# A change to a kernel

A Trainium2 kernel in raw Bass. Each change is traced through the code before it is run; then its result is given, and at the end why.

## The inputs

From the reference program:

~~~python
D_MODEL = 1024
BATCH = 1
SEQ = 512
DEPTH = 2
DEC_BATCH = 8
DEC_SEQ = 4
PAST_LEN = 4096
PAGE_SIZE = 128
N_A_LAYERS = DEPTH // 2
N_B_LAYERS = DEPTH - N_A_LAYERS
CONV_WIDTH = 31
D_FF = 4 * D_MODEL
N_HEADS = 8
QK_NOPE_DIM = 128
QK_ROPE_DIM = 64
V_HEAD_DIM = 128
Q_LORA = 768
KV_LORA = 256
ROPE_BASE = 10000.0
Q_BLOCK = 128
RMS_EPS = 1e-6
LN_EPS = 1e-5
ATTN_SCALE = (QK_NOPE_DIM + QK_ROPE_DIM) ** -0.5
kernel_name = 'yoco_conformer_conv_mla_decoder_step'
_drawn_inputs = setup_inputs
def setup_inputs(seed: int = 0) -> dict:
    key = jax.random.key(seed)
    ks = iter(jax.random.split(key, 40))
    f32 = jnp.float32
    n_pages = PAST_LEN // PAGE_SIZE
    n_used = DEC_BATCH * n_pages
    n_phys = (n_used * 5) // 4
    def nrm(shape, scale):
        return jax.random.normal(next(ks), shape, f32) * scale
    def gain(shape):
        return 1.0 + nrm(shape, 0.05)
    na, nbl = N_A_LAYERS, N_B_LAYERS
    d = D_MODEL
    page_table = jax.random.permutation(next(ks), n_phys)[:n_used].reshape(DEC_BATCH, n_pages).astype(jnp.int32)
    return {
        'x_prompt': nrm((BATCH, SEQ, d), 1.0),
        'x_sample': nrm((DEC_BATCH, DEC_SEQ, d), 1.0),
        'state_conv': nrm((na, DEC_BATCH, CONV_WIDTH - 1, d), 0.5),
        'cache_ckv': nrm((n_phys, PAGE_SIZE, KV_LORA), 1.0),
        'cache_kpe': nrm((n_phys, PAGE_SIZE, QK_ROPE_DIM), 1.0),
        'page_table': page_table,
        'g_mix': gain((DEPTH, d)),
        'g_ffn': gain((DEPTH, d)),
        'w_up': nrm((DEPTH, d, D_FF), d ** -0.5),
        'w_down': nrm((DEPTH, D_FF, d), 0.5 * D_FF ** -0.5),
        'w_pw1': nrm((na, d, 2 * d), d ** -0.5),
        'b_pw1': nrm((na, 2 * d), 0.02),
        'w_dw': nrm((na, CONV_WIDTH, d), CONV_WIDTH ** -0.5),
        'b_dw': nrm((na, d), 0.02),
        'g_cln': gain((na, d)),
        'b_cln': nrm((na, d), 0.02),
        'w_pw2': nrm((na, d, d), d ** -0.5),
        'b_pw2': nrm((na, d), 0.02),
        'g_kv_in': gain((d,)),
        'w_dkv': nrm((d, KV_LORA), d ** -0.5),
        'g_ckv': gain((KV_LORA,)),
        'w_kr': nrm((d, QK_ROPE_DIM), d ** -0.5),
        'w_uk': nrm((KV_LORA, N_HEADS, QK_NOPE_DIM), KV_LORA ** -0.5),
        'w_uv': nrm((KV_LORA, N_HEADS, V_HEAD_DIM), KV_LORA ** -0.5),
        'w_dq': nrm((nbl, d, Q_LORA), d ** -0.5),
        'g_q': gain((nbl, Q_LORA)),
        'w_uq': nrm((nbl, Q_LORA, N_HEADS * QK_NOPE_DIM), Q_LORA ** -0.5),
        'w_qr': nrm((nbl, Q_LORA, N_HEADS * QK_ROPE_DIM), Q_LORA ** -0.5),
        'w_o': nrm((nbl, N_HEADS * V_HEAD_DIM, d), (N_HEADS * V_HEAD_DIM) ** -0.5),
        'g_final': gain((d,)),
    }
def setup_inputs(seed=0):
    import zlib
    import numpy as np
    out = dict(_drawn_inputs(seed))
    spreads = {}
    factors = {'cache_ckv': 2.77,
     'cache_kpe': 5.254,
     'b_pw1': 2.716,
     'b_cln': 4.382,
     'b_pw2': 2.711,
     'g_q': 8.0}
    for name, (base, spread) in spreads.items():
        noise = np.random.default_rng([zlib.crc32(name.encode()), seed]).standard_normal(out[name].shape)
        drawn = base * np.exp(spread * noise) if base else spread * noise
        out[name] = __import__('jax').numpy.asarray(drawn.astype(out[name].dtype))
    for name, factor in factors.items():
        out[name] = (out[name] * factor).astype(out[name].dtype)
    return out
~~~

## The kernel

This version passes the check below. Parts that the changes do not touch are left out, as marked.

~~~python
from contextlib import ExitStack
import concourse.bass as bass
import numpy as np
from concourse import mybir
F32 = mybir.dt.float32
F32R = mybir.dt.float32r
I32 = mybir.dt.int32
ALU = mybir.AluOpType
ACT = mybir.ActivationFunctionType
AX = mybir.AxisListType
P = 128
D = 1024
DC = D // P
NP = 512
NB, NT = 8, 4
NS = NB * NT
T = NP + NS
HALF = T // 2
KH = DC // 2
FACTORS = 7
PAIR = FACTORS + 4
FF = 4096
FB = FF // D
PAIRS = (FB - 1) * DC // 2
# ... lines 25 to 38 left out
QL, KL = 768, 256
QC, KC = QL // P, KL // P
# ... lines 41 to 44 left out
CPS = PAST // CK
# ... lines 46 to 48 left out
SETS = 4
SK = CK // 2
NSC = NCH // 2
SPB = CPS // 2
# ... lines 53 to 58 left out
VEC, at = {}, 0
# ... lines 60 to 64 left out
NVEC = at
CON, at = {}, 0
for name, n in (("ident", P), ("ones", P), ("mask", NP), ("maskn", 2 * NS), ("ident4", SB)):
    CON[name] = at
    at += n
NCON = at
class Seq:
    def __init__(self, eng, sem, lag=0, n=0):
        self.eng, self.sem, self.n = eng, sem, n - lag
# ... lines 74 to 135 left out
        x.after = None if held[x.place] is None else max(held[x.place:x.place + wide] + [units[u - 1].after or 0])
# ... lines 137 to 148 left out
def decoder_program(nc, xT, hist, vecs, diags, cons, rope_tab, rows0, page_table, cache_ckv, cache_kpe, w_pw1, w_pw2, w_up, w_down,
# ... lines 150 to 160 left out
    LU = [m + DC for m in ML]
    LD = [m + PAIRS * PAIR for m in LU]
# ... lines 163 to 165 left out
    with ExitStack() as ctx:
        def sb(name, shape, dt=F32, to=ctx):
            return to.enter_context(nc.sbuf_tensor(name, shape, dt))
        def sem(name):
            return ctx.enter_context(nc.semaphore(name))
# ... lines 171 to 176 left out
        wh, wl = sb("wh", [P, 2, D], F32R), sb("wl", [P, 2, D], F32R)
        t0, t1 = sb("t0", [P, T]), sb("t1", [P, T])
        sq = sb("sq", [P, 2, T])
        acc = sb("acc", [P, T])
        rstd = sb("rstd", [P, T])
        vec, con = sb("vec", [P, NVEC]), sb("con", [P, NCON])
        qs = sb("qs", [P, KC + 2, NB, NS])
        eps = sb("eps", [P, 3])
# ... lines 185 to 194 left out
        ps = ctx.enter_context(nc.psum_tensor("ps", [P, 8, 512], F32))
# ... lines 196 to 259 left out
        yo = sb("yo", [P, DC, T], F32, last_mem)
# ... lines 261 to 271 left out
        sq_src, sq_out, sq_used = sem("sq_src"), sem("sq_out"), sem("sq_used")
# ... lines 273 to 282 left out
        y_in = sem("y_in")
# ... lines 284 to 294 left out
        kp_mm, kp_out = sem("kp_mm"), sem("kp_out")
        ko_mm, ko_out = sem("ko_mm"), sem("ko_out")
        n_mm, n_max, n_exp, n_pt, n_out = (sem(n) for n in ("n_mm", "n_max", "n_exp", "n_pt", "n_out"))
        zeros = sem("zeros")
        e_in, e_diff, e_exp, e_wn, e_fold, e_mm, e_out = (
# ... lines 300 to 306 stand in the diff
        ident4 = con[:, CON["ident4"]:CON["ident4"] + SB]
# ... lines 308 to 313 stand in the diff
            m = j % CB
            return nat[:, m - 2, :] if 2 <= m < CB - 1 else (nat0, nat1, nat6)[min(m, 2)][:, :]
        def rotaries(j):
            m = j % CB
            return kp[:, m - 2, :] if 2 <= m < CB - 1 else (kp0, kp1, kp6)[min(m, 2)][:, :]
        mask_new = con[:, CON["maskn"]:CON["maskn"] + 2 * NS].rearrange("p (a b) -> p a b", a=2)
        def halves(ap):
            return ap.rearrange("p (a b) -> p a b", a=2)
        def bank_of(u):
            return 4 if u == 2 else 2 * (units[u].out % 2)
        def acc_of(u):
            return ps[:, bank_of(u):bank_of(u) + 2, 0:HALF]
        TA, TB = slice(0, HALF), slice(HALF, T)
# ... lines 327 to 329 left out
        act_of = ((mh, ml), (mh2, ml2))
# ... lines 331 to 344 left out
        blocks5 = [slice(j * P, (j + 1) * P) for j in range(4)] + [slice(T - P, T)]
        RSTD = ps[:, 4:6, :].rearrange("p a b -> p (a b)")[:, 0:T]
# ... lines 347 to 350 left out
        TOFF = [0, 4 * P, 7 * P, 9 * P]
        TW = [4 * P, 3 * P, 2 * P, P]
# ... lines 353 to 355 left out
        qns = acc[:, 0:NH * NS].rearrange("p (h s) -> p h s", s=NS)
        def weight(w, u):
            un = units[u]
            at = un.place * KH * P
            return w[:, :, :].rearrange("p a b -> p (a b)")[:, at:at + un.nk * un.m].rearrange("p (c m) -> p c m", c=un.nk)
        def weight_raw(u):
# ... lines 362 to 366 left out
            if un.kind == "sum":
                return wsum[:, un.c, :, :]
            b = blocks[un.block]
            if b["name"] == "pw1":
                return raw[:, un.block % 2, :].rearrange("p (j c m) -> p j c m", j=2, c=DC)[:, un.col // P, :, :]
            place = raw[:, un.block % 2, 0:b["k"] * b["cols"]].rearrange("p (c m) -> p c m", c=b["k"])
            return place[:, un.k0:un.k0 + un.nk, un.col:un.col + P]
        def pair_raw(layer, q):
# ... lines 375 to 381 stand in the diff
        UV = [[at_u["uv", n, a] for a in range(2)] for n in range(NH // 2)]
        block = ctx.enter_context(nc.Block())
        @block.sync
        def _(sp):
            def place_of(n):
                b = blocks[n]
                return raw[:, n % 2, 0:b["k"] * b["cols"]].rearrange("p (c m) -> p c m", c=b["k"])
            def load(n):
                b, name, i = blocks[n], blocks[n]["name"], blocks[n]["n"]
                if n >= 2:
                    sp.wait_ge(w_lo, blocks[n - 2]["last"] + 1)
                    un = units[blocks[n - 2]["last"]]
                    if un.kind == "part":
                        sp.wait_ge(w_sum_dve, 2 * un.n + 2)
                        sp.wait_ge(w_sum_pool, 2 * un.n + 2)
                if name == "pw1":
                    sp.dma_start(raw[:, n % 2, :], w_pw1[i]).then_inc(w_in[n % 2], 16)
# ... lines 399 to 413 left out
            def shift(c):
                sp.wait_ge(u_out, 2 * c + 1)
                if c >= SLOTS:
                    sp.wait_ge(conv_mm, c - SLOTS + 1)
                n = GROUPS * pe_steps(c)
                for s in range(GROUPS):
                    for g in range(GROUPS if c < DC - 1 else GROUPS // 2):
                        to, of = moved(c, s, g)
                        sp.dma_start(to, of).then_inc(shift_in[c % SLOTS], 16)
                sp.dma_start(diag[:, c % SLOTS, 0:n, :], diags[c, :, 0:n, :]).then_inc(shift_in[c % SLOTS], 16)
            def first_block(j):
                at = slice(units[j].col * DC, (units[j].col + P) * DC)
                sp.dma_start(raw[:, 0, at], w_pw1[0, :, at]).then_inc((w_first, w_in[0])[j], 16)
            def load_x(i):
                sp.dma_start(x[:, 2 * i:2 * i + 2, :], xT[:, 2 * i:2 * i + 2, :]).then_inc(s_x[i], 16)
            sp.dma_start(vec[:, 0:VEC["w_dw"]], vecs[:, 0:VEC["w_dw"]]).then_inc(s_vec, 16)
# ... lines 430 to 434 left out
            sp.dma_start(con[:, :], cons).then_inc(s_con, 16)
            load(1)
            sp.dma_start(exs[:, :, :, :], hist).then_inc(s_hist, 16)
            sp.dma_start(vec[:, VEC["w_dw"]:NVEC], vecs[:, VEC["w_dw"]:NVEC]).then_inc(s_wdw, 16)
            sp.dma_start(pt[:, :], page_table).then_inc(s_idx, 16)
            sp.dma_start(r0[:, :], rows0).then_inc(s_idx, 16)
            for n in range(2, MB[0] + FB * DC - 2):
                if 3 <= n < DC + 3:
                    shift(n - 3)
                if n == units[U_PW2].block + 3:
                    sp.wait_ge(state_out, 2)
                    sp.dma_start(o_convp, sc[:, :, :]).then_inc(s_out, 16)
                    sp.dma_start(o_convs, ss_[:, :, :, :]).then_inc(s_out, 16)
                load(n)
            sp.wait_ge(s_out, 32)
            sp.wait_ge(mm, LD[0] - 4)
            sp.dma_start(rope[:, :, :], rope_tab).then_inc(s_att, 16)
            sp.dma_start(wuk[:, :, :, :], w_uk.rearrange("(c p) h d -> p c h d", p=P)).then_inc(s_att, 16)
            load(MB[0] + FB * DC - 2)
            sp.dma_start(wuv[:, :, :, :], w_uv.rearrange("(c p) h v -> p c h v", p=P)).then_inc(s_att, 16)
            sp.dma_start(wukT[:, :, :], w_ukT).then_inc(s_att, 16)
            load(MB[0] + FB * DC - 1)
            for n in range(MB[0] + FB * DC, units[U_WO].block):
                if blocks[n]["name"] == "qr" and blocks[n]["n"] == 0:
                    sp.wait_ge(src, FB * DC + 3)
                    sp.dma_start(o_ckv, kv[:, 0:KC, :]).then_inc(s_out, 16)
                    sp.dma_start(o_kpe, kv[0:ROPE, KC, :]).then_inc(s_out, 16)
# ... lines 462 to 471 stand in the diff
            def low(u):
                pool.wait_ge(w_hi, u + 1)
                pf.tensor_tensor(weight(wl, u), weight_raw(u), f32(weight(wh, u)), ALU.subtract).then_inc(w_lo, 1)
            def third_sum(layer, q):
                n = MB[layer] + DC // 2 + 2 * q
# ... lines 477 to 510 left out
            for k in range(CPS):
                pf.tensor_scalar(rows[:, :, k], pt[:, :], float(PAGE // RPC), None, ALU.mult).then_inc(pool_at, 1)
            pool.wait_ge(pool_at, CPS)
            for b in range(NB):
                pf.tensor_tensor(rows[:, b, :], rows[:, b, :], r0[:, :], ALU.add).then_inc(pool_at, 1)
# ... lines 516 to 527 left out
            def gather(j):
                if j >= CB:
                    pool.wait_ge(ko_mm, 1 + (j - CB) // 2 + 1)
                at = rows[:, j // CPS, j % CPS:j % CPS + 1]
# ... lines 532 to 560 left out
        def _(act):
            af = nc.scalar
# ... lines 563 to 565 left out
            def load_roots():
                af.activation(eps[:, 2:3], eps[:, 0:1], ACT.Sqrt).then_inc(act_at, 1)
                own()
            def high(u):
# ... lines 570 to 583 left out
                af.activation(weight(wh, u), weight_raw(u), ACT.Copy).then_inc(w_hi, 1)
# ... lines 585 to 587 left out
            def split_hi(dst, a, scale=1.0):
                af.activation(dst, a, ACT.Copy, scale=scale).then_inc(hi, 1)
            nsq = [0]
            def square(a):
                lo_sq()
                af.activation(sq[:, nsq[0] % 2, :], a, ACT.Square).then_inc(sq_out, 1)
                nsq[0] += 1
            def root_of(dim, e=0, to=None):
                root_in()
                af.activation(halves(to or rstd[:, :]), SUMS, ACT.Sqrt, bias=eps[:, e:e + 1],
                              scale=1.0 / dim).then_inc(root, 1)
            def rotate(u):
                for k in range(4):
# ... lines 601 to 603 left out
                    af.activation(t1[to, :] if copied else halves(t1[to, :]), a, ACT.Copy).then_inc(rot, 1)
# ... lines 605 to 737 left out
            for part in (slice(0, 64), slice(64, P)):
                at = slice(0, 2) if part.start == 0 else slice(2, 4)
                split_hi(kr[part, at, :], kv[part, KC, 0:NP].unsqueeze(1).to_broadcast([64, 2, NP]))
            af.activation(k_new[:, :, :], kv[:, :, NP:T], ACT.Copy).then_inc(kcopy, 1)
# ... lines 742 to 751 left out
            def rotary_samples(n):
# ... lines 753 to 755 left out
                for e in range(2):
                    for half in range(2):
                        af.activation(
                            qs[64 * half:64 * half + 64, KC + half, :, NT * (2 * n + e):NT * (2 * n + e + 1)],
                            t0[64 * e:64 * e + 64, NP:T].rearrange("p (b t) -> p b t", t=NT),
                            ACT.Copy).then_inc(kcopy, 1)
# ... lines 762 to 766 left out
            def keys_high(h):
                ahead(UK[h])
                act.wait_ge(mm, UK[h] + 1)
                af.activation(knh[:, :], ps[:, 2 * (UK[h] % 2), :], ACT.Copy).then_inc(k_hi, 1)
            def values_high(n, a):
# ... lines 772 to 774 left out
                af.activation(vv[:, n % 2, 0, 2 * a:2 * a + 2, :].rearrange("p a b -> p (a b)"),
                              ps[:, 2 * (u % 2), :], ACT.Copy).then_inc(v_hi, 1)
            max_, pt_, pv_ = Seq(act, sc_max), Seq(act, pt_mm), Seq(act, pv_mm)
            def queries_s():
                act.wait_ge(qa_mm, 1)
                for c in range(KC):
                    af.activation(qs[:, c, :, :].rearrange("p b (h t) -> p h b t", t=NT),
                                  ps[:, 3, c * NH * NS:(c + 1) * NH * NS].rearrange("p (h b t) -> p h b t", h=NH, t=NT), ACT.Copy).then_inc(kcopy, 1)
            def keys(i, groups):
                if i >= NSC:
                    return
                for g in groups:
                    act.wait_ge(kt_mm, 10 * i + g + 1)
                    af.activation(kt[:, ORDER[g], :], keys_at(10 * i + g), ACT.Copy).then_inc(kt_act, 1)
# ... lines 789 to 798 left out
            af.activation(v_new[:, :], ps[0:NS, 5, 0:KL], ACT.Copy).then_inc(kcopy, 1)
            root_in()
            af.activation(rstd[:, 0:4 + NS], ps[:, 6, 0:4 + NS], ACT.Sqrt, bias=eps[:, 0:1], scale=1.0 / QL).then_inc(root, 1)
# ... lines 802 to 806 left out
            for h in range(NH):
# ... lines 808 to 812 left out
                if h == 0:
                    act.wait_ge(s_out, 64)
                if h == NH - 1:
                    queries_s()
                for g in range(3):
                    pt_()
                    af.activation(pth[:, TGROUPS[g]], ps[:, 4 + g, 0:TGROUPS[g].stop - TGROUPS[g].start], ACT.Copy).then_inc(pt_hi, 1)
# ... lines 820 to 828 left out
                af.activation(mh[:, h, 0:NP], ps[:, 7, :], ACT.Copy).then_inc(pv_hi, 1)
                if h + 1 < NH and (h + 1) % 2 == 0:
                    rotary_samples((h + 1) // 2)
            def weights_out(b):
                act.wait_ge(e_diff, b + 1)
                af.activation(e_w[:, :, :], e_d[:, :, :], ACT.Exp, scale=SCALE).then_inc(e_exp, 1)
            def folded_out(b):
                act.wait_ge(e_mm, b + 1)
                af.activation(os_[:, :, :, NT * b:NT * b + NT].rearrange("p c h t -> p (c h) t"),
                              FOLDED.rearrange("p (a t) -> p a t", t=NT), ACT.Copy).then_inc(e_out, 1)
            def probs_out(i):
                act.wait_ge(kp_mm, i + 1)
                af.activation(pts[:, :, :].rearrange("p a b -> p (a b)"), ps[:, 5, :], ACT.Copy).then_inc(kp_out, 1)
            act.wait_ge(n_max, 2)
            for n in range(2):
                af.activation(sn[:, n, :], sn[:, n, :], ACT.Exp, bias=nmxn[:, n:n + 1], scale=SCALE,
# ... lines 845 to 847 left out
            af.activation(pn[:, :, :].rearrange("p a b -> p (a b)"), ps[0:NS, 5, 0:2 * P], ACT.Copy).then_inc(n_out, 1)
            keys(0, (8,))
            for i in range(NSC):
                act.wait_ge(ks_max, i + 1)
                af.activation(ss[:, :], ps[:, 3 + i % 2, :], ACT.Exp, bias=nmx[:, i % SETS:i % SETS + 1], scale=SCALE,
# ... lines 853 to 857 left out
                if i % SPB == SPB - 1:
                    weights_out(i // SPB)
            folded_out(NB - 1)
            act.wait_ge(s_mm, 1)
            af.activation(mh[:, :, NP:T], ps[:, 5, 0:NH * NS].rearrange("p (h s) -> p h s", s=NS), ACT.Copy).then_inc(s_hi, 1)
# ... lines 863 to 876 stand in the diff
            hi_, sq_, root_, own = Seq(dve, hi), Seq(dve, sq_out), Seq(dve, root), Seq(dve, dve_at)
            nsq = [0]
            def link(ins):
                ins.then_inc(dve_at, 1)
                own()
            nlo = [0]
            def low(dst, a, high, scale=None):
                nlo[0] += 1
                hi_()
                if scale is None:
                    df.tensor_tensor(dst, a, f32(high), ALU.subtract).then_inc(lo, 1)
                else:
                    df.scalar_tensor_tensor(dst, a, scale, f32(high), ALU.mult, ALU.subtract).then_inc(lo, 1)
            def low_done():
                dve.wait_ge(lo, nlo[0])
            def add_square(begin):
                sq_()
                a = sq[:, nsq[0] % 2, :]
                if begin:
                    df.tensor_copy(acc[:, :], a).then_inc(sq_used, 1)
                else:
                    df.tensor_tensor(acc[:, :], acc[:, :], a, ALU.add).then_inc(sq_used, 1)
                nsq[0] += 1
                dve.wait_ge(sq_used, nsq[0])
            def reciprocal(to=None):
                root_()
                r = to or rstd[:, :]
                link(df.reciprocal(r, r))
            def scaled(u, dst):
                dve.wait_ge(mm, u + 1)
                df.tensor_tensor(halves(dst), acc_of(u), halves(rstd[:, :]), ALU.mult).then_inc(freed, 1)
                dve.wait_ge(freed, units[u].done)
            df.memset(eps[:, 0:1], RMS_EPS).then_inc(setup, 1)
            df.memset(eps[:, 1:2], LN_EPS).then_inc(setup, 1)
# ... lines 911 to 917 left out
            df.tensor_tensor(weight(wl, 1), weight_raw(1), f32(weight(wh, 1)), ALU.subtract).then_inc(w_lo, 1)
# ... lines 919 to 924 left out
            def gates(c):
                dve.wait_ge(mm, 2 * c + 1)
                df.tensor_tensor(halves(t1[:, :]), acc_of(2 * c), halves(rstd[:, :]), ALU.mult).then_inc(gate_in, 1)
                dve.wait_ge(gate_in, c + 1)
                dve.sem_inc(freed, 1)
            def gated(c):
# ... lines 931 to 934 left out
                df.scalar_tensor_tensor(halves(ext[:, c, HIST:]), a, V("b_pw1", c), halves(t1[:, :]), ALU.add, ALU.mult).then_inc(u_out, 1)
                df.scalar_tensor_tensor(exs[:, c, :, HIST:], a[:, 1, HALF - NS:HALF].rearrange("p (b t) -> p b t", t=NT), V("b_pw1", c),
                                        t1[:, NP:T].rearrange("p (b t) -> p b t", t=NT), ALU.add, ALU.mult).then_inc(u_out, 1)
                dve.wait_ge(u_out, 2 * c + 2)
                dve.sem_inc(freed, 1)
            def sample_taps(c):
                w = vec[:, VEC["w_dw"] + c * TAPS:VEC["w_dw"] + (c + 1) * TAPS].unsqueeze(1).to_broadcast([P, NB, TAPS])
                for t in range(NT):
                    df.tensor_tensor(tap[:, :, t, :], exs[:, c, :, t:t + TAPS], w, ALU.mult).then_inc(dve_at, 1)
# ... lines 944 to 954 left out
            def finish(c):
                dve.wait_ge(conv_mm, c + 1)
                df.tensor_tensor(v[:, c, 0:NP], v[:, c, 0:NP], ps[:, conv_bank(c), :], ALU.add).then_inc(conv_used, 1)
                dve.wait_ge(conv_used, c + 1)
            def psum_taps(c):
# ... lines 960 to 963 left out
                df.scalar_tensor_tensor(v[:, c, 0:NP], ext[:, c, TAPS - 1:TAPS - 1 + NP], V("w_dw", c * TAPS + TAPS - 1), dst,
                                        ALU.mult, ALU.add).then_inc(conv_used, 1)
# ... lines 966 to 971 left out
            def square_to(total, begin):
                sq_()
                a = sq[:, nsq[0] % 2, :]
                if begin:
                    df.tensor_copy(total, a).then_inc(sq_used, 1)
                else:
                    df.tensor_tensor(total, total, a, ALU.add).then_inc(sq_used, 1)
                nsq[0] += 1
                dve.wait_ge(sq_used, nsq[0])
            def statistics(c):
# ... lines 982 to 986 left out
                for k in STAT_AFTER[c]:
                    df.scalar_tensor_tensor(halves(v[:, k, :]), halves(v[:, k, :]), V("b_dw", k), SUMS, ALU.add, ALU.subtract).then_inc(sq_src, 1)
# ... lines 989 to 1014 left out
            df.scalar_tensor_tensor(v[:, k, :], v[:, k, :], V("b_dw", k), mean[:, :], ALU.add, ALU.subtract).then_inc(sq_src, 1)
# ... lines 1016 to 1022 left out
            df.scalar_tensor_tensor(v[:, DC - 1, 0:NP], ps[:, conv_bank(DC - 1), :], V("b_dw", DC - 1), mean[:, 0:NP],
                                    ALU.add, ALU.subtract).then_inc(sq_src, 1)
# ... lines 1025 to 1063 left out
            def relu(dst, a, scale, sem_=None):
                ins = df.scalar_tensor_tensor(dst, a, 0.0, scale, ALU.max, ALU.mult)
# ... lines 1066 to 1191 left out
            def first_rotary():
# ... lines 1193 to 1201 left out
                df.tensor_tensor(t0[:, :], t0[:, :], t1[:, :], ALU.add).then_inc(src, 1)
                dve.wait_ge(src, FB * DC + 4)
# ... lines 1204 to 1207 left out
            def rotary_turn(n):
# ... lines 1209 to 1212 left out
                df.tensor_tensor(halves(t0[:, :]), acc_of(u), halves(cos), ALU.mult).then_inc(cos_out, 1)
                dve.wait_ge(rot, nrot[0])
                df.tensor_tensor(t1[:, :], t1[:, :], sin, ALU.mult).then_inc(freed, 1)
                dve.wait_ge(freed, units[u].done)
                dve.wait_ge(cos_out, n + 1)
                df.tensor_tensor(t0[:, :], t0[:, :], t1[:, :], ALU.add).then_inc(src, 1)
                dve.wait_ge(src, FB * DC + 4 + n)
            def rotary_split(n):
                hi_(2)
                nlo[0] += 2
                df.tensor_tensor(xh[64:P, QC, 0:NP], t0[0:64, 0:NP], f32(xh[0:64, QC, 0:NP]), ALU.subtract).then_inc(lo, 1)
                df.tensor_tensor(xl[0:64, QC, 0:NP], t0[64:P, 0:NP], f32(xl[64:P, QC, 0:NP]), ALU.subtract).then_inc(lo, 1)
            def rotary_samples(n):
                df.tensor_tensor(t0[:, NP:T], t0[:, NP:T], RS, ALU.mult).then_inc(rq_out, 1)
            def project(h):
# ... lines 1228 to 1230 left out
                df.tensor_tensor(qns[:, h, :], ps[:, 2 * (u % 2) + 1, HALF - NS:HALF], RS, ALU.mult).then_inc(freed, 1)
# ... lines 1232 to 1248 left out
            def softmax():
                for i in (3, 2, 1, 0):
                    sc_()
                    df.tensor_tensor_reduce(out=prob(i), in0=ps[:, SBANK[i], 0:P * (i + 1)], in1=mask_prompt(i), scale=NSC_Q[:, i:i + 1], scalar=BIG,
                                            op0=ALU.add, op1=ALU.min, accum_out=stat[:, 0, i:i + 1]).then_inc(sc_max, 1)
            def normed():
                exp_(4)
                link(df.reciprocal(stat[:, 2, :], stat[:, 1, :]))
                for i in (3, 2, 1, 0):
                    df.tensor_scalar(prob(i), prob(i), stat[:, 2, i:i + 1], None, ALU.mult).then_inc(pr_out, 1)
# ... lines 1259 to 1289 left out
            def collect(b):
# ... lines 1291 to 1293 left out
                at, g = SPB * (b % 2), NS * (b % SETS)
                for s in range(SETS):
                    df.tensor_copy(e_g[:, s, :, :], st[NS * s:NS * (s + 1), at:at + SPB, :]).then_inc(e_in, 1)
                df.tensor_copy(e_g[:, SETS, 0, :], stn[g:g + NS, b // SETS, :]).then_inc(e_in, 1)
            def folds(b):
# ... lines 1299 to 1301 left out
                for s in range(SETS):
                    df.tensor_tensor(fold_w[NS * s:NS * (s + 1), b % 2, :, :], ident32.unsqueeze(1).to_broadcast([NS, SPB, NS]),
                                     wn[:, s, :].unsqueeze(2).to_broadcast([NS, SPB, NS]), ALU.mult).then_inc(e_fold, 1)
                g = b % SETS
                df.tensor_scalar(fold_new[NS * g:NS * (g + 1), g, :], ident32, wn[:, SETS, 0:1], None, ALU.mult).then_inc(e_fold, 1)
            def weights(b):
# ... lines 1308 to 1316 left out
                df.tensor_scalar(wn[:, :, :], e_w[:, :, :], e_m[:, 2:3], None, ALU.mult).then_inc(e_wn, 1)
# ... lines 1318 to 1325 left out
            df.tensor_scalar(nmxn[:, :], stn[:, :, 0], -SCALE, None, ALU.mult).then_inc(n_max, 2)
            keys(0, (3, 5, 7, 9))
            for i in range(NSC):
                dve.wait_ge(ks_mm, i + 1)
                m = st[:, i % SETS, 0:1]
                link(df.tensor_reduce(m, ps[:, 3 + i % 2, :], AX.X, ALU.max))
                df.tensor_scalar(nmx[:, i % SETS:i % SETS + 1], m, -SCALE, None, ALU.mult).then_inc(ks_max, 1)
# ... lines 1333 to 1342 left out
                    folds(i // SPB - 1)
            folds(NB - 1)
            values_out(NSC - 1)
            dve.wait_ge(s_hi, 1)
            df.tensor_tensor(ml[:, :, NP:T], ps[:, 5, 0:NH * NS].rearrange("p (h s) -> p h s", s=NS), f32(mh[:, :, NP:T]), ALU.subtract).then_inc(s_lo, 1)
# ... lines 1348 to 1369 stand in the diff
            lo_, root_ = Seq(pe, lo), Seq(pe, root, 1)
            nsum = [0]
            def begin(u):
                pe.wait_ge(w_lo, u + 1)
                if units[u].out > 2:
                    pe.wait_ge(freed, units[u].out - 1)
            def product(u, ah, al, fresh=False, cols=None, norm_at=None, early_at=None):
                begin(u)
                hw, lw = weight(wh, u), weight(wl, u)
                nk = units[u].nk
                cols = cols or [(h, slice(h * HALF, (h + 1) * HALF), HALF) for h in range(2)]
                for k in range(nk):
# ... lines 1382 to 1386 left out
                    if k == early_at:
                        pe.wait_ge(half_sum, 1)
                        total(early_ones[:, :], acc).then_inc(half_mm, 1)
                    for n, (w, a) in enumerate(((hw, ah), (hw, al), (lw, ah))):
# ... lines 1391 to 1394 left out
            def sums():
                nsum[0] += 1
                pe.wait_ge(sq_used, sum(NORMS[:nsum[0]]))
# ... lines 1398 to 1401 left out
            def query_sums():
                nsum[0] += 1
                pe.wait_ge(sq_used, sum(NORMS[:nsum[0]]))
# ... lines 1405 to 1407 left out
                tf.matmul(ps[:, 6, 4:4 + NS], ones, acc[:, NP:T], start=True, stop=True).then_inc(sum_mm, 1)
# ... lines 1409 to 1460 left out
            def mean_part(a, begin, end):
                for h in range(2):
                    m = tf.matmul(ps[:, 6 + h, 0:HALF], invd[:, :], a[:, h * HALF:(h + 1) * HALF], start=begin, stop=end)
                return m
            def small_part(bank, at, a):
                for j, b in enumerate(blocks5):
                    m = tf.matmul(ps[:, bank, at + 2 * j:at + 2 * j + 1], a[:, b], invd[:, 0:1], start=True, stop=True)
                return m
            pe.wait_ge(stat_in, 1)
            small_part(5, 0, acc)
            small_part(5, 1, acc2).then_inc(small_mm, 1)
            mean_part(acc, True, False)
            pe.wait_ge(sq_src, DC)
            small_part(4, 0, v[:, DC - 1, :])
            pe.wait_ge(sq_out, 2 * DC)
            small_part(4, 1, sq[:, (2 * DC - 1) % 2, :]).then_inc(small_mm, 1)
            mean_part(v[:, DC - 1, :], False, True).then_inc(mean_mm, 1)
            nsum[0] += 1
            pe.sem_inc(sum_mm, 1)
            pe.wait_ge(rs_out, 1)
            for j in range(5):
                at = slice(0, P) if j < 4 else slice(P - NS, P)
# ... lines 1483 to 1490 stand in the diff
            def factor(u, i, ah, al, part):
                pe.wait_ge(w_lo, u + i + 1)
                hw, lw = weight(wh, u + i), weight(wl, u + i)
                for k in range(KH):
                    for n, (w, a) in enumerate(((hw, ah), (hw, al), (lw, ah))):
                        m = tf.matmul(factor_out(u, i), w[:, k, :], part(a, k), start=(k == 0 and n == 0), stop=(k == KH - 1 and n == 2))
                m.then_inc(mm, 1)
            def down_half(u, ah, al):
# ... lines 1499 to 1502 left out
                hw, lw = weight(wh, u), weight(wl, u)
                for k in range(KH):
                    for n, (w, a) in enumerate(((hw, ah), (hw, al), (lw, ah))):
                        for h in range(2):
                            m = tf.matmul(acc_of(u)[:, h, :], w[:, k, :], a[:, k0 + k, h * HALF:(h + 1) * HALF],
                                          start=(k0 == 0 and k == 0 and n == 0), stop=(k0 > 0 and k == KH - 1 and n == 2))
                m.then_inc(mm, 1)
            def mlp(layer, ah, al):
                product(ML[layer], ah, al, True)
# ... lines 1512 to 1518 left out
                for q in range(PAIRS):
# ... lines 1520 to 1523 left out
                    factor(u, 0, ah, al, b11)
# ... lines 1525 to 1527 left out
                    factor(u, 2, ah, al, b21)
# ... lines 1529 to 1531 left out
                    factor(u, 5, ah, al, b22)
                    factor(u, 6, th, tl, tokens(T3))
                    pe.wait_ge(u_copy, g + 1)
                    pe.wait_ge(u_first, g + 1)
                    for j in range(2):
                        for e in range(2):
                            if q % (DC // 2) == 0 and j == 0:
                                lo_(KH)
# ... lines 1540 to 1546 stand in the diff
            sums()
            product(U_KV + 1, xh, xl)
            product(U_KR, xh, xl)
            product(U_DQ, mh, ml)
            sums()
            for c in range(1, QC):
                product(U_DQ + c, mh, ml)
            whole = [(0, slice(0, NP), NP)]
            def keys_product(h):
                product(UK[h], kh, kl, cols=whole)
            def values_product(n, a):
                u = UV[n][a]
                begin(u)
                hw, lw = weight(wh, u), weight(wl, u)
                for j in (2 * a, 2 * a + 1):
                    out = ps[:, 2 * (u % 2), (j % 2) * 2 * P:(j % 2 + 1) * 2 * P]
                    for c in range(KC):
                        for m_, (k, w) in enumerate(((kh, hw), (kh, lw), (kl, hw))):
                            m = tf.matmul(out, k[:, c, j * P:(j + 1) * P], w[:, c, :], start=(c == 0 and m_ == 0), stop=(c == KC - 1 and m_ == 2))
                m.then_inc(mm, 1)
            def scores(h):
# ... lines 1568 to 1570 left out
                for i in (3, 2, 1, 0):
# ... lines 1572 to 1580 left out
                    tf.matmul(out, qr, kr[:, 2 - e, 0:n], start=False, stop=True).then_inc(sc_mm, 1)
            def turned(h):
                pe.wait_ge(pr_out, 4 * h + 4)
                for j in range(4):
                    for i in range(j, 4):
                        at = (3 * P if j == 3 else 0) + (i - j) * P
                        at = at - P if j == 3 else at
# ... lines 1588 to 1591 left out
            def outputs(h):
                pe.wait_ge(freed, units[UV[h // 2][1]].done)
                for j in range(4):
                    if j < 3:
                        pe.wait_ge(pt_lo, 3 * h + j + 1)
                    at = slice(TOFF[j], TOFF[j] + TW[j])
                    out = ps[:, 7, j * P:NP]
                    vh, vl = (vv[:, (h // 2) % 2, k, j, (h % 2) * P:(h % 2 + 1) * P] for k in range(2))
                    tf.matmul(out, vh, pth[:, at], start=(j == 0), stop=False)
                    tf.matmul(out, vh, ptl[:, at], start=False, stop=False)
                    m = tf.matmul(out, vl, pth[:, at], start=False, stop=(j == 3))
                m.then_inc(pv_mm, 1)
# ... lines 1604 to 1748 left out
            for h in range(NH):
                for k in range(KC):
                    m = tf.matmul(ps[:, 5, h * NS:(h + 1) * NS], wuv[:, k, h, :], os_[:, k, h, :], start=(k == 0), stop=(k == KC - 1))
            m.then_inc(s_mm, 1)
            out_first(U_WO + 1, range(DC))
            pe.wait_ge(s_lo, 1)
            for c in range(2):
                out_second(U_WO + c)
# ... lines 1757 to 1776 stand in the diff
    import concourse.bacc as bacc
    from concourse.bass_utils import run_bass_kernel_spmd as run_kernel
    n = np.asarray
    features = lambda a: n(a).reshape(-1, P).T
    tokens = np.concatenate([n(x_prompt)[0], n(x_sample).reshape(NS, D)], 0)
    vecs = np.concatenate(
        [features(a) for a in (n(g_mix)[0], n(g_ffn)[0], g_kv_in, n(g_mix)[1], n(g_ffn)[1], g_final, n(b_pw1)[0],
# ... lines 1784 to 1793 left out
    cons = np.concatenate([np.eye(P), np.ones((P, P)),
                           np.zeros((P, NP - P)), tri, new, np.tile(np.eye(SB), (P // SB, 1))], 1).astype(np.float32)
    rows0 = ((np.arange(P) % 4) * 4)[:, None] + np.arange(CPS)[None, :]
    taps = np.zeros((GROUPS * STEPS, D), np.float32)
# ... lines 1798 to 1826 left out
~~~

## The check

Each version is built for the chip and then run in the instruction-level simulator with its race detector on. The run must end, and the outputs must be finite and agree with the reference within bounds. A version can fail by a data race, a semaphore race, a deadlock, NaN or inf, wrong values, a read of memory that it has not written, or a refusal by the build. The simulator fills memory that was never written with NaN and refuses most reads of bytes that still belong to an earlier tile. The race detector takes semaphore waits and drains, with what follows from them, as order. Queue order serves between TensorE's matmuls and transposes, except in the row-tile case below; on another engine it does not order a compute instruction's write after an earlier compute instruction's read, whatever the distance. It also counts as data races, when nothing orders them, two engines on one PSUM bank and 32-partition quadrant, reads included; two matmuls from different row tiles of one tiling mode into one bank and quadrant; and two Pool instructions in which different Q7 cores both read or both write the same 16 partitions, the cores being counted from each operand's start partition. A wait on an engine's compute instruction covers its earlier compute instructions. Most reads of SBUF or PSUM bytes last written under another tensor's name are refused, padding included.

## Change 1, to the kernel above

~~~diff
--- before.py
+++ after.py
@@ -300,7 +300,8 @@
             sem(n) for n in ("e_in", "e_diff", "e_exp", "e_wn", "e_fold", "e_mm", "e_out"))
         s_mm, s_hi, s_lo = sem("s_mm"), sem("s_hi"), sem("s_lo")
         y_out, s_out = sem("y_out"), sem("s_out")
-        f_mm, f_sum, f_root, f_recip = (sem(n) for n in ("f_mm", "f_sum", "f_root", "f_recip"))
+        f_mm, f_root, f_recip = (sem(n) for n in ("f_mm", "f_root", "f_recip"))
+        last_mm, last_in, last_sq = sem("last_mm"), sem("last_in"), sem("last_sq")
         ident = con[:, CON["ident"]:CON["ident"] + P]
         ones = con[:, CON["ones"]:CON["ones"] + P]
         cos, sin = rope[:, 0, :], rope[:, 1, :]
@@ -308,6 +309,16 @@
         ident32 = ident4[0:NS, :]
         def V(name, c=0):
             return vec[:, VEC[name] + c:VEC[name] + c + 1]
+        NORMS = [DC, DC, DC, DC, KC, QC, DC, DC]
+        PARTS = (slice(0, 2 * P), slice(2 * P, T))
+        PART_BLOCKS = ((0, 1), (2, 3, 4))
+        PART_ROOTS = (slice(0, 2), slice(2, 5))
+        PART_SUMS = (ps[:, 6:8, 0], ps[:, 0:3, 0])
+        SQUARES = sum(NORMS) - 2
+        def last_out(i, h):
+            return ps[:, bank_of(LD[1] + DC - 2 + i) + h, 0:PARTS[h].stop - PARTS[h].start]
+        def last_square(i, h):
+            return sq[:, (SQUARES + i) % 2, PARTS[h]]
         def mask_prompt(i):
             return con[:, CON["mask"] + 384 - P * i:CON["mask"] + 512]
         def latents(j):
@@ -375,7 +386,6 @@
             n = MB[layer] + DC // 2 + 2 * q
             place = raw[:, n % 2, :].rearrange("p (c m) -> p c m", c=DC)
             return (place[:, 0:KH, 0:P], place[:, KH:DC, 0:P], place[:, 0:KH, P:2 * P], place[:, KH:DC, P:2 * P])
-        NORMS = [DC, DC, DC, DC, KC, QC, DC, DC]
         PROJ = [at_u["uq", h, 0] for h in range(NH)]
         QR = [at_u["qr", n, 0] for n in range(NH // 2)]
         UK = [at_u["uk", h, 0] for h in range(NH)]
@@ -462,10 +472,11 @@
                 load(n)
             for n in range(units[U_WO].block, len(blocks)):
                 load(n)
-            for c in range(DC):
-                sp.wait_ge(y_out, c + 1)
-                sp.dma_start(o_y[:, c, :], yo[:, c, :]).then_inc(s_out, 16)
-            sp.wait_ge(s_out, 64 + 16 * DC)
+            for h in range(2):
+                for c in range(DC):
+                    sp.wait_ge(y_out, h * DC + c + 1)
+                    sp.dma_start(o_y[:, c, PARTS[h]], yo[:, c, PARTS[h]]).then_inc(s_out, 16)
+            sp.wait_ge(s_out, 64 + 32 * DC)
         @block.gpsimd
         def _(pool):
             pf = nc.gpsimd
@@ -863,14 +874,31 @@
             for c in range(DC):
                 new_x(U_WO + c, xh2, "g_ffn1")
             mlp(1, "g_ffn1")
-            for c in range(DC):
+            for c in range(DC - 2):
                 u = LD[1] + c
                 ahead(u)
                 act.wait_ge(freed, units[u].done)
                 square(x[:, c, :])
                 af.activation(yo[:, c, :], x[:, c, :], ACT.Copy, scale=V("g_final", c)).then_inc(y_in, 1)
-            act.wait_ge(f_sum, 1)
-            af.activation(t0[:, 16:21], t0[:, 0:5], ACT.Sqrt, bias=eps[:, 0:1], scale=1.0 / D).then_inc(f_root, 1)
+            def last_squared(i, h):
+                act.wait_ge(last_in, 2 * h + i + 1)
+                af.activation(last_square(i, h), x[:, DC - 2 + i, PARTS[h]], ACT.Square).then_inc(last_sq, 1)
+            def last_scaled(i, h):
+                c = DC - 2 + i
+                af.activation(yo[:, c, PARTS[h]], x[:, c, PARTS[h]], ACT.Copy, scale=V("g_final", c)).then_inc(y_in, 1)
+            def last_root(h):
+                act.wait_ge(f_mm, 2 * h + 1)
+                af.activation(t0[:, PART_ROOTS[h]], PART_SUMS[h], ACT.Sqrt, bias=eps[:, 0:1], scale=1.0 / D).then_inc(f_root, 1)
+            act.wait_ge(sq_used, SQUARES)
+            for i in range(2):
+                last_squared(i, 0)
+                last_scaled(i, 0)
+            last_squared(0, 1)
+            last_scaled(0, 1)
+            last_root(0)
+            last_squared(1, 1)
+            last_scaled(1, 1)
+            last_root(1)
         @block.vector
         def _(dve):
             df = nc.vector
@@ -1348,22 +1376,35 @@
             for c in range(DC):
                 new_x(U_WO + c, xl2, xh2, "g_ffn1")
             mlp(1, FB * DC + 3 + NH // 2)
-            for c in range(DC):
+            for c in range(DC - 2):
                 u = LD[1] + c
                 dve.wait_ge(mm, u + 1)
                 df.tensor_tensor(halves(x[:, c, :]), acc_of(u), halves(x[:, c, :]), ALU.add).then_inc(freed, 1)
-                if c < DC - 1:
-                    add_square(c == 0)
-            dve.wait_ge(f_mm, 1)
-            link(df.tensor_copy(t0[:, 0:5], ps[:, 7, 0:5]))
+                add_square(c == 0)
+            def last_x(i, h):
+                dve.wait_ge(last_mm, 2 * h + i + 1)
+                xp = x[:, DC - 2 + i, PARTS[h]]
+                df.tensor_tensor(xp, last_out(i, h), xp, ALU.add).then_inc(last_in, 1)
+            def last_recip(h):
+                dve.wait_ge(f_root, h + 1)
+                r = t0[:, PART_ROOTS[h]]
+                df.reciprocal(r, r).then_inc(f_recip, 1)
+            def outputs(h, cs):
+                for c in cs:
+                    df.tensor_tensor(yo[:, c, PARTS[h]], yo[:, c, PARTS[h]], RSTD[:, PARTS[h]], ALU.mult).then_inc(y_out, 1)
+            last_x(0, 0)
+            last_x(1, 0)
+            last_x(0, 1)
+            last_recip(0)
+            dve.wait_ge(y_in, 2 * DC - 2 + 2)
             dve.wait_ge(f_mm, 2)
-            df.tensor_tensor(t0[:, 0:5], ps[:, 6, 0:5], t0[:, 0:5], ALU.add).then_inc(f_sum, 1)
-            dve.wait_ge(f_root, 1)
-            df.reciprocal(t0[:, 16:21], t0[:, 16:21]).then_inc(f_recip, 1)
-            dve.wait_ge(y_in, 2 * DC)
-            dve.wait_ge(f_mm, 3)
-            for c in range(DC):
-                df.tensor_tensor(yo[:, c, :], yo[:, c, :], RSTD, ALU.mult).then_inc(y_out, 1)
+            outputs(0, range(3))
+            last_x(1, 1)
+            outputs(0, range(3, DC))
+            last_recip(1)
+            dve.wait_ge(y_in, 2 * DC + 2)
+            dve.wait_ge(f_mm, 4)
+            outputs(1, range(DC))
         @block.tensor
         def _(pe):
             tf = nc.tensor
@@ -1483,8 +1524,6 @@
                 m = tf.matmul(RSTD[:, j * P:j * P + (P if j < 4 else NS)], rs[:, j:j + 1].to_broadcast([P, P]), ident[:, at],
                               start=True, stop=True)
             m.then_inc(rs_mm, 1)
-            for i in range(2):
-                tf.matmul(ps[:, i, 0:NP], ones, con[:, CON["mask"]:CON["mask"] + NP], start=True, stop=True)
             product_pair(U_PW2, mh, ml)
             for c in range(2, DC):
                 product(U_PW2 + c, mh, ml)
@@ -1540,7 +1579,7 @@
                             if j == 1 and e == 0:
                                 pe.wait_ge(u_read, g + 1)
                             down_half(u + FACTORS + 2 * j + e, *act_of[q // (DC // 2) % 2])
-                for j in range(DC):
+                for j in range(DC if layer == 0 else DC - 2):
                     product(LD[layer] + j, *act_of[(FB - 1) % 2], j == 0)
             mlp(0, xh, xl)
             product(U_KV, xh, xl, 2)
@@ -1757,20 +1796,43 @@
             for c in range(2, DC):
                 product(U_WO + c, mh, ml)
             mlp(1, xh2, xl2)
-            def last_sums(bank, a):
-                for j, b in enumerate(blocks5):
-                    m = tf.matmul(ps[:, bank, j:j + 1], a[:, b], ones[:, 0:1], start=True, stop=True)
+            def last_half(i, h, at=None):
+                u = LD[1] + DC - 2 + i
+                ah, al = act_of[(FB - 1) % 2]
+                begin(u)
+                for k in range(DC):
+                    if k == at:
+                        broadcast(0)
+                    for n, (w, a) in enumerate(((wh, ah), (wh, al), (wl, ah))):
+                        m = tf.matmul(last_out(i, h), weight(w, u)[:, k, :], a[:, k, PARTS[h]],
+                                      start=(k == 0 and n == 0), stop=(k == DC - 1 and n == 2))
+                m.then_inc(last_mm, 1)
+            def column_sums(h, a, begin, end):
+                for i, j in enumerate(PART_BLOCKS[h]):
+                    m = tf.matmul(PART_SUMS[h][:, i:i + 1], a[:, blocks5[j]], ones[:, 0:1], start=begin, stop=end)
+                return m
+            def broadcast(h):
+                pe.wait_ge(f_recip, h + 1)
+                for j in PART_BLOCKS[h]:
+                    at = slice(0, P) if j < 4 else slice(P - NS, P)
+                    m = tf.matmul(RSTD[:, j * P:j * P + (P if j < 4 else NS)], t0[:, j:j + 1].to_broadcast([P, P]), ident[:, at],
+                                  start=True, stop=True)
                 m.then_inc(f_mm, 1)
-            pe.wait_ge(sq_used, sum(NORMS) - 1)
-            last_sums(7, acc)
-            pe.wait_ge(sq_out, sum(NORMS))
-            last_sums(6, sq[:, (sum(NORMS) - 1) % 2, :])
-            pe.wait_ge(f_recip, 1)
-            for j in range(5):
-                at = slice(0, P) if j < 4 else slice(P - NS, P)
-                m = tf.matmul(RSTD[:, j * P:j * P + (P if j < 4 else NS)], t0[:, 16 + j:17 + j].to_broadcast([P, P]), ident[:, at],
-                              start=True, stop=True)
-            m.then_inc(f_mm, 1)
+            last_half(0, 0)
+            last_half(1, 0)
+            last_half(0, 1)
+            pe.wait_ge(sq_used, SQUARES)
+            column_sums(0, acc, True, False)
+            pe.wait_ge(last_sq, 2)
+            column_sums(0, sq[:, SQUARES % 2, :], False, False)
+            column_sums(0, sq[:, (SQUARES + 1) % 2, :], False, True).then_inc(f_mm, 1)
+            last_half(1, 1, DC // 2)
+            pe.wait_ge(last_sq, 3)
+            column_sums(1, acc, True, False)
+            column_sums(1, sq[:, SQUARES % 2, :], False, False)
+            pe.wait_ge(last_sq, 4)
+            column_sums(1, sq[:, (SQUARES + 1) % 2, :], False, True).then_inc(f_mm, 1)
+            broadcast(1)
 def kernel(x_prompt, x_sample, state_conv, cache_ckv, cache_kpe, page_table, g_mix, g_ffn, w_up, w_down,
            w_pw1, b_pw1, w_dw, b_dw, g_cln, b_cln, w_pw2, b_pw2, g_kv_in, w_dkv, g_ckv, w_kr, w_uk, w_uv,
            w_dq, g_q, w_uq, w_qr, w_o, g_final):
~~~

### Trace

1. Hunks in diff order.
 - Semaphores: `f_sum` goes; `last_mm`, `last_in`, `last_sq` come.
 - New constants: `PARTS` (256 and 288 tokens), `PART_SUMS` (column 0 of banks 6,7 and of banks 0,1,2), `SQUARES`, `last_out`, `last_square`. `NORMS` moves up.
 - Sync: output stores per part, final wait `64 + 32 * DC`.
 - ScalarE: the last two columns become per-part squares, scales and roots.
 - VectorE: `last_x`, `last_recip`, and `outputs` in parts.
 - TensorE: two matmuls into banks 0,1 removed; `mlp` stops at `DC - 2` for layer 1; new `last_half`, `column_sums`, `broadcast`.

2. Square counts. `NORMS` sums to 32+2+6+16 = 56, so `SQUARES` is 54. The loop over `DC - 2` adds six squares after 48, giving `sq_used` 54. ScalarE waits for 54 before `last_squared(0, 0)`. Slot 54 % 2 = 0 was last read for square 52, and slot 1 for square 53; both reads are covered. Part 1 of slot 0 is disjoint from part 0, which TensorE may still be reading.

3. `last_mm` and `last_in`. TensorE issues halves (0,0), (1,0), (0,1), (1,1), raising `last_mm` to 1, 2, 3, 4. VectorE's waits `2 * h + i + 1` are 1, 2, 3, 4 in that order. ScalarE waits for `last_in` with the same formula and order. Each count has one meaning.

4. `y_in`. The old wait was `2 * DC` = 16 with eight visible increments at the end, so eight come earlier. Now 8 + 6 = 14, part 0 brings 16, part 1 brings 18. The waits are `2*DC-2+2` = 16 and `2*DC+2` = 18, so both counts fit.

5. `f_mm` runs 1 (sums 0), 2 (broadcast 0), 3 (sums 1), 4 (broadcast 1). Roots wait for 1 and 3, outputs for 2 and 4. `f_root` and `f_recip` run 1, 2. During `last_half(1, 1)` at k = 4, `broadcast(0)` needs `f_recip` 1, which comes from `last_recip(0)`, after `last_root(0)`. ScalarE reaches that root after `last_squared(0, 1)`, needing only `last_x(0, 1)`, already fed by `last_mm` 3. There is no cycle there.

6. Is bank 4 shared while VectorE reads RSTD? `outputs(0, ...)` reads columns 0 to 255, and `broadcast(1)` writes columns 256 to 511 of the same bank. `broadcast(1)` waits for `f_recip` 2, and `last_recip(1)` stands after `outputs(0, range(3, DC))` on VectorE. A wait on that instruction covers the earlier reads, so the bank is safe.

7. Accumulation groups. `column_sums(0, ...)` puts blocks 0 and 1 in banks 6 and 7; part 1 puts blocks 2, 3, 4 in three banks. The Trainium skill's PSUM page states that `first_mm` clears bits over a whole bank and written quadrants. One group per bank keeps three successive passes intact. `broadcast(0)` inside `last_half(1, 1)` starts in bank 4 and leaves the open output bank alone.

8. Output stores. The Sync loop waits for `y_out` 1 to 16; VectorE writes part 0 channels 0 to 7, then part 1. `s_out` ends at 64 + 16·16 = 320 = 64 + 32·8. The removed matmuls into banks 0,1 precede products that start afresh, and no printed line reads their values.

9. Weights for the last two units. `ahead(u)` is now called only to LD[1]+5. The ring has four places and a full unit takes two, so unit LD[1]+7 follows LD[1]+5. Whether `ahead(LD[1] + 5)` issues that split is in left-out lines. No printed wait needs `mm` for the last two units.

10. Are banks 0,1,2 free when `column_sums(1, acc, True, False)` runs? That call follows `last_half(1, 1)` after only `pe.wait_ge(last_sq, 3)`. Count 3 covers `last_x(0, 1)`, not `last_x(1, 1)`. The bank of half (1,1) is `bank_of(LD[1] + 7) + 1`: bank 3 for even `out` of LD[1]+6, bank 1 for odd. Parity must be counted.

11. Unit count from printed names: pw1 16, pw2 8, layer-0 MLP 8 + 132 + 8 = 148, giving 172. KV takes 2, KR 1, DQ 6: 181. UQ 8, QR 4, UK 8, UV 8: 209. So U_WO is 209, ML[1] is 217, LU[1] 225, LD[1] 357, provided no other unit hides in the left-out lists. LD[1]+6 = 363 and LD[1]+7 = 364.

12. Does `out` share the parity of u? Attention mixes `2 * (u % 2)` for UK, UV and `project` with `acc_of(u)` for QR, and alternation holds only if they agree. Twelve pairs per layer drop an even number of outputs, since each pair's count is multiplied by 12. So `out` of 364 is even: `last_out(1, ·)` lies in banks 0 and 1, `last_out(0, ·)` in banks 2 and 3.

13. Consequence on that count. `last_half(1, 1)` fills bank 1 and `last_x(1, 1)` reads it after `last_mm` 4. TensorE then writes `PART_SUMS[1][:, 1:2]`, column 0 of bank 1, on `last_sq` 3 alone. On VectorE, `last_x(1, 1)` comes after three `outputs(0, ...)` instructions, so the overwrite can well land first. Nothing orders the read of bank 1 with that write; `last_sq` 4 is awaited only before the final pass. This is a data race on bytes and on the bank, with a damaged column as its effect.

14. Other new operands: roots read PSUM as `[P, 2]` and `[P, 3]` on ScalarE, which may read PSUM; widths 256 and 288 fit one bank; `t0[:, 0:5]` is written before it is broadcast.

15. Weighing. Semaphore arithmetic closes everywhere printed. The riskiest access is the part-1 sum in bank 1 against `last_x(1, 1)`. It would be harmless only if a left-out unit shifted the parity so that this half sat in bank 3, where banks 0 to 2 would all be drained. The printed names count to the harmful parity, so a data race is forecast, with real uncertainty about the hidden unit list.

Verdict before the run: it fails with a data race (chance of passing: 46 in 100).

### Result

The version failed with a data race.

~~~text
PsumBankConflict: PSUM bank conflict (core 0): DVE READ(ps) and the earlier PE WRITE(ps) both use PSUM bank 1, partitions 0-31, and nothing orders them: the earlier instruction is PE instruction #10236 and engine DVE is only synchronized with PE instructions through #10234.
Prior Instruction I-17821 :  PE Matmult out=[dt.float32@ps_set+512:[[4096, 128], [512, 1]]] in=[dt.float32@con_set+128:[[864, 128], [1, 1]], dt.float32@acc_set+384:[[544, 128], [1, 128]]] start_tensor_calc=True stop_tensor_calc=False tile_size=(128, 128) tile_position=(0, 0) 
Current Instruction I-6366 : DVE TensorTensor wait:S[last_mm]>=4 out=[dt.float32@x_set+4064:[[4352, 128], [1, 288]]] in=[dt.float32@ps_set+512:[[4096, 128], [1, 288]], dt.float32@x_set+4064:[[4352, 128], [1, 288]]] op=AluOpType.add  update:S[last_in]++1
~~~

## Trying a fix

Step 13 found it: PE #10236 is block 3 of `column_sums(1, acc, True, False)` in bank 1, and I-6366 is `last_x(1, 1)`, ordered only after #10234. The sums need three banks already drained at `last_sq` 3; banks 5, 6, 7 qualify without a later wait.

~~~diff
--- before.py
+++ after.py
@@ -314,5 +314,5 @@
         PART_BLOCKS = ((0, 1), (2, 3, 4))
         PART_ROOTS = (slice(0, 2), slice(2, 5))
-        PART_SUMS = (ps[:, 6:8, 0], ps[:, 0:3, 0])
+        PART_SUMS = (ps[:, 6:8, 0], ps[:, 5:8, 0])
         SQUARES = sum(NORMS) - 2
         def last_out(i, h):
~~~

Bank 1 gets no write after `last_half(1, 1)`. `f_recip` 1, awaited in `broadcast(0)`, follows `last_root(0)`, so banks 6 and 7 are drained. The first-part RSTD lies wholly in bank 4, and `broadcast(1)` overwrites bank 5 only after `f_recip` 2, hence after `last_root(1)`. Earlier bank 5 readers on VectorE and ScalarE are covered by `last_sq` 3. The remaining risk is a second fault in the tail, which the stopped run never reached. Chance of passing: 88 in 100.

The patched version passed the check.

The run confirms the change of banks: the part-1 sums stay early, on `last_sq` 3, and no wait is added; the patched version was not run on a chip. It cures the fault and gives up no overlap. Banks 6 and 7 now serve both parts' sums, and bank 5 serves the part-1 sums and then the tail of `RSTD`; this reuse rests on `f_recip` 1 and 2. Count 3 of `last_sq` alone does not drain banks 6 and 7, because ScalarE issues `last_root(0)` after the square that raises it; the wait for `f_recip` 1 inside `last_half(1, 1)` does. No other printed line needs mending.

## Why change 1 failed

The rule, in the check and on the Trainium skill's PSUM page, is that two engines on one bank and quadrant need an order. A chip would be harmed: that page describes `PSUM_COLLISION` and wrong reads, and column 0 can be overwritten before it is added. In the kernel before the change the final sums used banks 7 and 6, apart from the product banks 0 to 3.

The trace in hindsight. Steps 10 and 13 decided it: the part-1 sum in bank 1, admitted by `last_sq` 3 alone. Step 12 rested on the left-out unit list when it took `out` of 364 as even; the message settles the bank, since the read is at `ps_set+512`. Step 9 rested on left-out lines for `ahead`; the patched version keeps that loop and passes, so the check finds no fault there.

To carry over. When a reduction is moved into PSUM banks that output halves used, check that the wait before its first write covers the read of the last half in each bank, by the actual bank of each half and not by an earlier half's semaphore count.
